# A change to a kernel

A Trainium2 kernel in raw Bass. Each change is traced through the code before it is run; then its result is given, and at the end why.

## The inputs

From the reference program:

~~~python
D_MODEL = 1024
BATCH = 1
SEQ = 256
DEPTH = 1
CHUNK = 64
N_META = 16
META_PAD = (CHUNK - N_META % CHUNK) % CHUNK
RMS_EPS = 1e-6
GLA_HEADS = 4
GLA_DK = D_MODEL // 8
GLA_DV = D_MODEL // 4
GLA_GATE_RANK = 16
GLA_GATE_NORM = 16.0
GLA_QK = GLA_HEADS * GLA_DK
GLA_VW = GLA_HEADS * GLA_DV
SSD_D_INNER = 2 * D_MODEL
SSD_HEADDIM = 64
SSD_HEADS = SSD_D_INNER // SSD_HEADDIM
SSD_GROUPS = 4
SSD_HPG = SSD_HEADS // SSD_GROUPS
SSD_STATE = 128
SSD_CONV = 4
SSD_BC = SSD_GROUPS * SSD_STATE
SSD_XBC = SSD_D_INNER + 2 * SSD_BC
PEER_HEADS = 8
PEER_N_KEYS = 128
PEER_N_EXPERTS = PEER_N_KEYS * PEER_N_KEYS
PEER_KEY_DIM = 256
PEER_HALF = PEER_KEY_DIM // 2
PEER_TOPK = 16
PEER_BLOCK = 256
IN_SPLITS = (GLA_QK, GLA_QK, GLA_VW, GLA_VW, GLA_GATE_RANK, SSD_D_INNER, SSD_XBC, SSD_HEADS, D_MODEL, D_MODEL)
IN_WIDTH = GLA_QK * 2 + GLA_VW * 2 + GLA_GATE_RANK + SSD_D_INNER + SSD_XBC + SSD_HEADS + 2 * D_MODEL
DEPTH_2 = 2
N_A_LAYERS = DEPTH_2 // 2
RET_HEADS = 4
def setup_inputs(seed=0):
    out = dict(first_inputs(seed))
    for name, value in second_inputs(seed + 1).items():
        if name != "x":
            out[name + "_2"] = value
    return out
def setup_inputs(seed=0):
    import zlib
    import numpy as np
    out = dict(_drawn_inputs(seed))
    spreads = {}
    factors = {'ret_norm_post_2': 3.301, 'kv_norm_2': 4.5, 'sb_norm_pre_2': 4.268, 'sb_norm_post_2': 4.96}
    for name, (base, spread) in spreads.items():
        noise = np.random.default_rng([zlib.crc32(name.encode()), seed]).standard_normal(out[name].shape)
        drawn = base * np.exp(spread * noise) if base else spread * noise
        out[name] = __import__('jax').numpy.asarray(drawn.astype(out[name].dtype))
    for name, factor in factors.items():
        out[name] = (out[name] * factor).astype(out[name].dtype)
    return out
~~~

## The kernel

This version passes the check below. Parts that the changes do not touch are left out, as marked.

~~~python
import math
from contextlib import ExitStack
import numpy as np
import concourse.bass as bass
from concourse import mybir
F32 = mybir.dt.float32
F32R = mybir.dt.float32r
U32 = mybir.dt.uint32
ALU = mybir.AluOpType
ACT = mybir.ActivationFunctionType
AX = mybir.AxisListType
D = 1024
NM = 16
TX = 256
T = NM + TX
NTOP = 16
EPS = 1e-6
CH = 1024
NR = 4
NS = 5
AHEAD = 4
# ... lines 22 to 27 stand in the diff
P_LNMIX, P_BGATE, P_GLAN, P_CONVW, P_CONVB, P_DTB, P_ALOG, P_SSDN = 0, 8, 12, 14, 110, 134, 135, 136
P_RPRE, P_KVN, P_SBN, P_FFN, P_FIN, P_GATE2 = 152, 160, 168, 176, 184, 192
NPAR = P_GATE2 + 512
B_FFN, B_FIN, B_RPOST, B_SPOST, B_D = 0, 1024, 2048, 3072, 4096
C_ID, C_SCAN, C_AHEAD, C_IOTA = 0, 128, 128 + 4 * T, 384 + 4 * T
# ... lines 33 to 37 left out
def gates_and_xs():
    at = [8240, 5136]
    out = []
    for which in GATES_XS:
        out.append(("T", "w_in", at[which], 1, 1024))
        at[which] += 128
    return out
def tile_order():
    return [
        ("T", "small", 0, 1, 1024), ("T", "w_in", 512, 4, 1024), ("T", "w_in", 0, 4, 1024), ("T", "w_in", 1024, 8, 1024),
        ("N", "w_in", 2048, 2, 1024),
        ("T", "w_in", 7184, 8, 1024), *gates_and_xs(),
        ("T", "w_up_gla", 0, 8, 1024),
        ("N", "w_in", 3088, 4, 1024),
# ... lines 52 to 59 stand in the diff
        ("N", "sb_w_out_2", 0, 2, 2048),
    ]
def chunk_plan():
# ... lines 63 to 65 left out
        group = 4 if kind == "T" and k > 1024 else 1
        chunks += [(kind, name, c0 + width * (g + i), kk, k) for g in range(0, n, group) for kk in range(k // rows)
                   for i in range(group)]
# ... lines 69 to 75 stand in the diff
EARLY, TILES, SLOTS = 9, 10, 17
SPARE_OF = (7, 7, 6, 4, 4, 5, 5, None, 0, 0, None)
EXTRA = [FIRST_PQ + NR + n for n in range(len(SPARE_OF))]
IN_RING = [i for i in range(len(KINDS)) if i not in EXTRA]
RING_AT = {i: n for n, i in enumerate(IN_RING)}
def last_of_pair(n):
    return PEER_END - 1 - (PEER_END - 1 - n) % NS
class Signal:
    def __init__(self, sem):
        self.sem, self.count, self.at = sem, 0, {}
    def up(self, *names):
        self.count += 1
        for name in names:
            self.at[name] = self.count
        return self.sem, 1
    def of(self, *names):
        return self.sem, max(self.at[name] for name in names)
# ... lines 93 to 95 left out
    def of(self, *names):
        return self.sem, max(self.at.get(name, 1) for name in names)
# ... lines 98 to 104 left out
        self.engine, self.seen = engine, {}
    def wait_ge(self, sem, value):
        if self.seen.get(sem.name, 0) < value:
            self.seen[sem.name] = value
            self.engine.wait_ge(sem, value)
PAUSE = ("pause",)
class Strand:
    def __init__(self, steps):
        self.steps, self.over = steps, False
    def go(self):
        for step in self.steps:
            if step is PAUSE:
                return
            yield step
        self.over = True
def order_of_work():
    done = set()
    at = {"split": 0, "next": 0, "limit": PEER_END, "bank": 0, "steps": 1, "banks": (0, 1, 2, 3)}
    sides, mid, late, pending, mixed = [], [], [], [], []
    def say(*step):
        done.add(step)
        return step
# ... lines 127 to 140 left out
    def split(i):
        if i < min(len(KINDS), at["limit"]) and i == at["split"]:
            at["split"] += 1
            yield say("split", i)
            if pending:
                yield say("extra", pending.pop(0))
    def next_chunk(kind):
        i = at["next"]
        assert KINDS[i] == kind, (i, kind)
        at["next"] = i + 1
        for n in range(at["split"], i + AHEAD + 1):
            yield from split(n)
# ... lines 153 to 179 left out
    def stream_N(what, blocks, kt, evict, ready=None):
        for blk in range(blocks):
            banks = [stream_bank(), stream_bank()]
            for kk in range(kt // 2):
                yield from next_chunk("N")
                i = at["next"] - 1
                for tt in range(2):
                    for k in range(2):
                        if ready:
                            yield from ready(2 * kk + k)
                        yield say("N", what, i, banks[tt], tt, 2 * kk + k, 2 * kk + k == kt - 1, k == 1)
                    if kk == kt // 2 - 1:
                        yield from evict(blk, tt, i, banks[tt])
                    if tt == 0:
                        yield from side_step(2)
                        yield from side_step(3)
                done.add(("used", i))
                yield from side_step()
# ... lines 198 to 234 left out
        for _ in range(4):
# ... lines 236 to 253 left out
        for _ in range(5):
# ... lines 255 to 303 left out
        for _ in range(5 if g else 8):
# ... lines 305 to 312 left out
        for _ in range(3):
            yield PAUSE
        yield say("ssd_state", g)
        for _ in range(2):
# ... lines 317 to 359 left out
        for _ in range(3 if g == 0 else 1):
# ... lines 361 to 442 left out
    def pq(f, i, b):
# ... lines 444 to 451 left out
    holds, slot_of = {}, {}
# ... lines 453 to 462 left out
    def gather(m):
        names = [j for j in range(SLOTS if m < LAST_WIDE else TILES) if slot_free(j)]
        if not names:
            return None
        j = min(names, key=lambda j: holds.get(j, -1))
        before = holds.get(j)
        slot_of[m], holds[j] = j, m
        return say("gather", m, j, before)
    def peer_side():
        for _ in range(2):
            yield from first_topk.go()
        ahead, n_ahead, m_next, waiting = first_topk, 0, 0, []
        def gathers(limit=256):
            nonlocal m_next
            while m_next < limit and (limit == 8 or ("top", m_next // 16, 3) in done):
                step = gather(m_next)
                if step is None:
                    return
                yield step
                m_next += 1
        def weighed():
            ms = waiting.pop(0)
            if len(ms) > 1 and ("weigh", *ms) not in done:
                yield say("weigh", *ms)
            for x in ms:
                yield ("sum", x, ms[0] if len(ms) > 1 else None)
                done.add(("expert", x))
# ... lines 490 to 493 left out
        for _ in range(4):
            yield PAUSE
        group, quiet, tile, fenced = [], [], None, False
# ... lines 497 to 509 stand in the diff
                        yield say("weigh", *ms)
            while waiting and ("scores", 14, 2) in done:
                yield from weighed()
            size = 4 if m < 228 else 2 if m < 248 else 1
            if len(group) == size:
                quiet.append(group)
                group = []
            behind = 1 if ("scores", 10, 2) in done else 3
            while quiet and (("scores", 14, 2) in done or quiet[0][-1] + behind <= m):
                ms = quiet.pop(0)
                yield say("gelu", *ms)
                waiting.append(ms)
# ... lines 522 to 524 left out
            if m < 8 or 12 <= m < 24 or m >= 24 and m % 3 == 0:
                h = n_ahead // 2
                if n_ahead < 16 and any((("scores", 2 * h + 1 - e, 1 + e) in done) for e in range(2)) and n_ahead <= m // 16 + 2:
                    yield from ahead.go()
                    if ahead.over:
                        n_ahead += 1
                        ahead = Strand(topk(n_ahead) if n_ahead < 16 else iter(()))
# ... lines 532 to 573 stand in the diff
            yield say("rope", held.pop(0))
    yield from stream_T("rope", range(16), rope)
    yield say("h_final")
# ... lines 577 to 583 left out
    def ret_side():
        for h in range(4):
            yield say("ret_scores", h)
            yield PAUSE
            while ("v", h) not in done:
# ... lines 589 to 596 left out
        for h in range(4):
            while ("v", 4 + h) not in done:
                yield PAUSE
            yield say("ret_gate", h)
            if h < 2:
                yield PAUSE
                yield PAUSE
# ... lines 604 to 616 stand in the diff
        yield from make("ret", min(16, k + 4))
    yield from stream_N("y1", 2, 16, plain("y1"), ready=ret_ready)
    first = [at["banks"][(at["bank"] + n) % 4] for n in range(1, 5)]
# ... lines 620 to 635 left out
    def key(f, i, b):
        yield say("key", f, i, b)
# ... lines 638 to 642 left out
    yield from stream_T("key", range(8), key)
    yield from side_all()
    def sb_side():
        def gating():
            for h in range(8):
                while ("v2", 4 + h // 2) not in done or ("sb_out", h) not in done:
# ... lines 649 to 698 left out
    def query(f, i, b):
        yield say("query_scale", f, i, b)
        done.add(("query", f))
    def v2(blk, tt, i, b):
# ... lines 703 to 705 left out
    def sg(blk, tt, i, b):
# ... lines 707 to 718 left out
    def y2(blk, tt, i, b):
# ... lines 720 to 724 left out
def build(nc, stream, par, rows, con1, con2, xin, xt, meta, subk, peer_uv, out):
    ctx = ExitStack()
    with ctx:
# ... lines 728 to 738 left out
        XH = in_slab("XH", 2 * NS * CH, XW)
        XL = in_slab("XL", 2 * NS * CH + XW, XW)
        C1 = sb("C1", [128, NC1])
        PAR = sb("PAR", [128, NPAR])
        SM = sb("SM", [128, 512])
        AR = sb("AR", [128, ARENA])
        ARR = nc.alloc_sbuf_tensor_at("ARR", [128, ARENA], F32R, offset=nc.sbuf_base - 4 * ARENA)
        ps = [ctx.enter_context(nc.psum_tensor(f"ps{i}", [128, 512], F32)) for i in range(8)]
        scr = nc.dram_tensor("scr", [2, 32, 128], F32).ap()
        ident = C1[:, C_ID:C_ID + 128]
# ... lines 749 to 802 left out
        H = place("H", 25600, 2048).rearrange("p (i d) -> p i d", i=2)
        MXH, MXL = ARR[:, 16848:16848 + 2048], ARR[:, 16848 + 2048:16848 + 4096]
# ... lines 805 to 808 left out
        S = [place(f"S{i}", 8192 + 2048 * i, 2048).rearrange("p (f k) -> p f k", f=16) for i in range(2)]
# ... lines 810 to 841 left out
        QR = place("QR", 4608, 4096).rearrange("p (f t) -> p f t", f=16)
# ... lines 843 to 845 left out
        RX = place("RX", 20992, 1536).rearrange("p (j t) -> p j t", j=6)
# ... lines 847 to 859 left out
        ret_at = [8 * TX + TX * f if f < 8 else TX * (f - 8) for f in range(16)]
        cos, sin = CS[:, 0:256], CS[:, 256:512]
        ntri, none = K2[:, E_NTRI:E_NTRI + 128], K2[:, E_NONE:E_NONE + 128]
        RH, SR = SM[:, 20:22], SM[:, 120:122]
# ... lines 864 to 878 left out
        def picks_of(ms):
            i, c = pick_of(ms[0])
            return i, slice(c, pick_of(ms[-1])[1] + 1)
        s_raw = [sem(f"tile_loaded{i}") for i in range(NR)]
# ... lines 883 to 892 left out
        def raw_count(i):
            return s_raw[RING_AT[i] % NR], 16 * (RING_AT[i] // NR + 1)
        def tensor_program(pe, hi, lo, prod, side, act, dve, pool):
            on = Passed(pe)
            free, slot_of, uses, summed = {}, {}, {}, {}
# ... lines 898 to 902 left out
            def bank(b):
                if free.get(b):
                    on.wait_ge(*free[b])
            def features(key, at, stride=TX, xh=XH, xl=XL):
                offset = at if isinstance(at, list) else [at + stride * k for k in range(16)]
                return lambda k, t0, n: (xh[:, offset[k] + t0:offset[k] + t0 + n], xl[:, offset[k] + t0:offset[k] + t0 + n], dve.of((key, k)))
            def from_wide(k, t0, n):
                xh, xl, c = wide_home("sb", k)
# ... lines 911 to 918 stand in the diff
                n = i - LAST["small"]
                if what == "qkv":
                    return (NM, TX) if 5 <= n < 9 else (0, T)
# ... lines 922 to 926 left out
            for step, *at in order_of_work():
                if step == "begin":
                    on.wait_ge(*dve.of("ones"))
                    for _ in range(WARMING):
# ... lines 931 to 938 left out
                elif step == "T":
# ... lines 940 to 942 left out
                    ws = slice(k % 8 * 128, k % 8 * 128 + 128)
                    if i == 0:
                        o, by = ps[b][:, 0:n], lambda j: slice(128 * j, 128 * j + 128)
# ... lines 946 to 949 left out
                        for j in (k - 2,) if k < 7 else (5, 6, 7):
                            if j >= 0:
                                _, low, ready = moving[what](j, t0, n)
# ... lines 953 to 1163 left out
                elif step == "h_turn":
# ... lines 1165 to 1169 left out
                    pe.transpose(ps[b][:, 128:256], H[:, 1, f], ident).then_inc(*side.up(("h_turn", k)))
# ... lines 1171 to 1174 left out
                elif step == "scores":
# ... lines 1176 to 1179 left out
                    on.wait_ge(*act.of(("pq", f0 + n - 1)))
# ... lines 1181 to 1190 left out
                elif step == "gather":
                    m, j, _ = at
                    slot_of[m], uses[j] = j, uses.get(j, 0) + 1
                    summed[m] = (s_uv[j], 16 * uses[j])
                elif step == "sum":
                    m, group = at
                    i, c = pick_of(m)
                    d, rows_in = DG[:, m % 4, :], slots[slot_of[m]][:, 1024:2048]
                    h, k = divmod(c, 16)
                    on.wait_ge(*(dve.of(("diagonal", m)) if group is None else act.of(("diagonal", m))))
# ... lines 1201 to 1206 left out
                            t.then_inc(*side.up("sum_half"))
                    t.then_inc(*side.up(("sum", m), ("sums", i)))
                elif step == "tile_add":
# ... lines 1210 to 1222 stand in the diff
                elif step == "tables":
                    on.wait_ge(*dve.of("table_roots"))
                    bank(6)
# ... lines 1226 to 1229 left out
                elif step == "vg":
                    blk, tt, i, b = at
                    free[b] = act.of(("vg", blk, tt))
                elif step == "ret_scores":
                    h, = at
                    b = 4 + h % 2
                    on.wait_ge(*dve.of(("rope", 4 + h)))
# ... lines 1237 to 1243 left out
                elif step == "ret_out":
# ... lines 1245 to 1247 left out
                    on.wait_ge(*act.of(("vg", h, 1)))
# ... lines 1249 to 1255 left out
                elif step in ("ret_x", "sb_x"):
                    f = at[0]
                    b = 4 + f % 4
                    on.wait_ge(*dve.of(("ret_gate", f // 4) if step == "ret_x" else ("sb_gate", f // 2)))
                    bank(b)
                    pe.transpose(ps[b][:, 0:128], ON[:, 0, 128 * f:128 * f + 128], ident)
                    pe.transpose(ps[b][:, 128:256], ON[:, 1, 128 * f:128 * f + 128], ident).then_inc(*side.up((step, f)))
# ... lines 1263 to 1266 left out
                elif step == "sb_post":
# ... lines 1268 to 1271 left out
                    on.wait_ge(*dve.of(("y2", 1, 0)))
# ... lines 1273 to 1283 left out
                elif step == "y_home":
                    k, b = at
                    on.wait_ge(*dve.of("ret_diagonals", ("y1", 1, 1)))
# ... lines 1287 to 1312 left out
                elif step == "sb_scores":
                    h, = at
                    b = 4 + 2 * (h % 2)
                    on.wait_ge(*dve.of(("two_keys", h // 2 * 2), ("query", h)))
# ... lines 1317 to 1341 left out
        def scalar_program(a, hi, lo, prod, side, act, dve, pool):
            on = Passed(a)
            slot_of, fence, exp_and_ln = {}, None, False
# ... lines 1345 to 1347 left out
            for step, *at in order_of_work():
# ... lines 1349 to 1384 left out
                elif step == "fence":
                    fence = side.of(("sum", at[0]))
# ... lines 1387 to 1467 left out
                elif step == "oT":
                    i, g = at
                    on.wait_ge(*side.of(("oT", i, g)))
                    a.activation(XH[:, 8 * T:].rearrange("p (j g t) -> p j g t", g=2, t=TX)[:, :, g, 128 * i:128 * i + 128],
                                 ps[4 + 3 * g][:, :].rearrange("p (j t) -> p j t", j=4), ACT.Copy,
                                 scale=par_(P_GLAN + g)).then_inc(*act.up(("oT", i, g)))
# ... lines 1474 to 1506 left out
                elif step == "abs":
# ... lines 1508 to 1510 left out
                    for r in range(4 * half, 4 * half + 4):
                        m = M[:, g % 2, i, r, :]
                        a.activation(m, m, ACT.Abs, bias=STN[:, i, 8 * g + r:8 * g + r + 1], scale=-1.0).then_inc(*act.up())
                elif step == "decay_exp":
                    g, = at
                    on.wait_ge(*act.now())
                    a.activation(M[:, g % 2, :, :, :], M[:, g % 2, :, :, :], ACT.Exp, scale=-1.0).then_inc(*act.up(("decay_exp", g)))
# ... lines 1518 to 1537 left out
                elif step == "yT":
# ... lines 1539 to 1541 left out
                    a.activation(XH[:, y_at[f]:y_at[f] + TX], ps[4 + f % 4][:, 0:TX], ACT.Copy, scale=par_(P_SSDN + f)).then_inc(*act.up(("yT", f)))
                elif step == "mix":
                    f, = at
                    on.wait_ge(*dve.of(("yb", f)))
                    a.activation(MXH[:, TX * f:TX * f + TX], GA[:, f, :], ACT.Copy, scale=0.5).then_inc(*act.up(("mix", f)))
                elif step == "out_add":
                    blk, tt, i, b = at
                    if blk == 0:
                        on.wait_ge(*dve.of(("out_add", 0, tt)))
                        a.activation(HN[:, tt, 0:512], H[:, tt, 0:512], ACT.Square, accum_out=SM[:, 24 + tt:25 + tt]).then_inc(*act.up())
                elif step == "h_turn":
                    k, = at
                    on.wait_ge(*side.of(("h_turn", k)))
                    on.wait_ge(*prod.of((LAST["yb"], 1)))
                    a.activation(XH[:, TX * k:TX * k + TX], ps[k % 4 + 4 * (1 - k // 4)][:, 0:TX], ACT.Copy,
                                 scale=par_(P_FFN + k)).then_inc(*act.up(("h_turn", k)))
# ... lines 1558 to 1563 left out
                elif step == "pq":
# ... lines 1565 to 1568 left out
                    a.copy(QT[:, f // 2 % 2, f % 2, :], ps[b][:, 0:TX]).then_inc(*act.up(("pq", f)))
                elif step == "scores":
# ... lines 1571 to 1576 left out
                    for i in range(2):
                        a.activation(S[i][:, f0:f0 + n, :],
                                     ps[b][:, 256 * i + 128 * j0:256 * i + 128 * (j0 + n)].rearrange("p (f k) -> p f k", f=n),
                                     ACT.Copy, scale=SM[:, 24 + i:25 + i]).then_inc(*act.up(*[("scores", f) for f in range(f0, f0 + n)]))
# ... lines 1581 to 1587 left out
                elif step == "gelu":
                    i, c = picks_of(at)
                    on.wait_ge(*dve.of(("dot", at[-1])))
                    a.activation(CC[:, i, c], AV[:, i, c], ACT.Gelu_apprx_tanh, scale=SM[:, 24 + i:25 + i]).then_inc(*act.up(("gelu", at[0])))
                elif step == "sum":
                    m, group = at
                    if group is not None:
                        i, c = pick_of(m)
                        on.wait_ge(*dve.of(("weigh", group)))
# ... lines 1597 to 1608 stand in the diff
                    on.wait_ge(*dve.of(("tile_add", i, half)))
                    on.wait_ge(*act.now())
                    a.activation(J, H[:, i, 512 * half:512 * half + 512], ACT.Square, accum_out=SM[:, c:c + 1]).then_inc(*act.up())
                elif step == "tile_square2":
                    i, half = at
                    c = 20 + 2 * half + i
                    on.wait_ge(*dve.of(("tile_gain", i, half)))
                    on.wait_ge(*act.now())
                    a.activation(J, HN[:, i, 512 * half:512 * half + 512], ACT.Square, accum_out=SM[:, c:c + 1]).then_inc(*act.up("tile_squares"))
                elif step == "mid_roots":
                    root("mid", SM[:, 16:20])
                elif step == "rx":
# ... lines 1621 to 1623 left out
                    if f >= 4:
                        on.wait_ge(*dve.of(("rope", f // 2 - 2)))
                    a.copy(RX[:, j, :], ps[b][:, 0:TX]).then_inc(*act.up(("rx", f)))
                elif step == "vg":
                    blk, tt, i, b = at
                    on.wait_ge(*prod.of((i, tt)))
                    on.wait_ge(*dve.of("roots_kept"))
                    if blk < 4:
                        a.activation(VN[:, tt, 512 * blk:512 * blk + 512], ps[b][:, :], ACT.Copy,
                                     scale=SR[:, tt:tt + 1]).then_inc(*act.up(("vg", blk, tt)))
                    else:
                        a.activation(SGR[:, tt, 512 * (blk - 4):512 * (blk - 4) + 512], ps[b][:, :], ACT.Silu,
                                     scale=SR[:, tt:tt + 1]).then_inc(*act.up(("vg", blk, tt)))
# ... lines 1637 to 1643 left out
                elif step == "ret_gate":
                    h, = at
                    on.wait_ge(*dve.of("ret_bias"))
                    for i in range(2):
                        n, o = 2 * h + i, ON[:, i, 512 * h:512 * h + 512]
                        on.wait_ge(*act.of(("ret_rows", h, i)))
                        a.activation(o, o, ACT.Identity, bias=SM[:, 112 + n:113 + n], scale=SM[:, 16 + n:17 + n]).then_inc(
                            *act.up(("ret_gate", h, i)))
                elif step in ("ret_x", "sb_x"):
                    f = at[0]
                    h, _, c = wide_home(step[:-2], f)
                    on.wait_ge(*side.of((step, f)))
                    if step == "ret_x" and f >= 8:
                        on.wait_ge(*prod.of((LAST["vg"], 1)))
                    elif step == "sb_x" and f < 8:
                        on.wait_ge(*prod.of((LAST["v2"], 1)))
                    elif step == "sb_x":
                        on.wait_ge(*side.of(("sb_sums", 7)))
                    a.activation(h[:, c:c + TX], ps[4 + f % 4][:, 0:TX], ACT.Copy).then_inc(*act.up((step, f)))
# ... lines 1663 to 1673 left out
                elif step == "y_home":
                    k, b = at
                    on.wait_ge(*side.of(("y_home", k)))
                    on.wait_ge(*prod.of((LAST["y1"], 1)))
                    a.activation(XH[:, TX * k:TX * k + TX], ps[b][:, 0:256], ACT.Copy, scale=par_(P_KVN + k)).then_inc(*act.up(("xkv", k)))
                elif step == "sb_feature":
                    k, b = at
                    on.wait_ge(*dve.of(("xkv", k)))
                    a.activation(XH[:, 8 * TX + TX * k:8 * TX + TX * k + TX], ps[b][:, 0:256], ACT.Copy,
                                 scale=par_(P_SBN + k)).then_inc(*act.up(("xsb", k)))
# ... lines 1684 to 1692 left out
                elif step == "key":
                    f, i, b = at
                    on.wait_ge(*prod.of((i, 1)))
                    a.copy(KS[:, f, :], ps[b][:, 0:TX]).then_inc(*act.up(("key", f)))
                elif step == "v2_copy":
# ... lines 1698 to 1700 left out
                    a.activation(VN[:, tt, 512 * blk:512 * blk + 512], ps[b][:, :], ACT.Copy, scale=RH[:, tt:tt + 1]).then_inc(
                        *act.up(("v2", blk, tt)))
                elif step == "sg":
# ... lines 1704 to 1706 left out
                    a.activation(SGR[:, tt, 512 * blk:512 * blk + 512], ps[b][:, :], ACT.Silu, scale=RH[:, tt:tt + 1]).then_inc(
# ... lines 1708 to 1742 left out
        def vector_program(v, hi, lo, prod, side, act, dve, pool):
            on = Passed(v)
            slot_of, landed, uses = {}, {}, {}
# ... lines 1746 to 1793 left out
            for step, *at in order_of_work():
# ... lines 1795 to 2056 left out
                elif step == "mix":
                    f, = at
                    t = slice(TX * f, TX * f + TX)
                    on.wait_ge(*act.of(("mix", f)))
                    v.scalar_tensor_tensor(MXL[:, t], GA[:, f, :], 0.5, MXH[:, t].bitcast(F32), ALU.mult, ALU.subtract).then_inc(
# ... lines 2062 to 2068 left out
                elif step == "h_turn":
                    k, = at
                    t = slice(TX * k, TX * k + TX)
                    on.wait_ge(*act.of(("h_turn", k)))
                    v.scalar_tensor_tensor(XL[:, t], ps[k % 4 + 4 * (1 - k // 4)][:, 0:TX], par_(P_FFN + k), XH[:, t].bitcast(F32), ALU.mult,
                                           ALU.subtract).then_inc(*dve.up(("h_turn", k)))
# ... lines 2075 to 2116 left out
                elif step == "rows_weighted":
                    on.wait_ge(s_rows, GAINS["ffn"])
                    for i in range(2):
                        v.tensor_tensor(HN[:, i, :], H[:, i, :], GW, ALU.mult).then_inc(*dve.up("rows_weighted"))
                elif step == "gather":
                    m, j, _ = at
                    slot_of[m], uses[j] = j, uses.get(j, 0) + 1
                    landed[m] = (s_uv[j], 16 * uses[j])
                elif step == "dot":
                    m, = at
                    i, c = pick_of(m)
                    u = slots[slot_of[m]][:, 0:1024]
# ... lines 2129 to 2136 left out
                elif step == "sum":
                    m, group = at
                    if group is None:
                        i, c = pick_of(m)
                        on.wait_ge(*act.of(("gelu", m)))
                        on.wait_ge(*side.of(("sum", m - 4)))
                        v.tensor_scalar(DG[:, m % 4, :], ident, CC[:, i, c:c + 1], WT[:, i, c:c + 1], ALU.mult, ALU.mult).then_inc(
                            *dve.up(("diagonal", m)))
                elif step == "tables_in":
                    v.tensor_tensor(SM[:, 32:40], par_(P_FIN, 8), par_(P_RPRE, 8), ALU.mult).then_inc(*dve.up("final_gain"))
                elif step == "tile_add":
                    i, half = at
# ... lines 2149 to 2160 stand in the diff
                    on.wait_ge(s_rows, GAINS["final"])
                    on.wait_ge(*dve.of(("tile_add", i, half)))
                    v.tensor_tensor(HN[:, i, c], H[:, i, c], gfin[:, c], ALU.mult).then_inc(*dve.up(("tile_gain", i, half)))
                elif step == "mid_roots":
# ... lines 2165 to 2179 left out
                    v.tensor_tensor(rr, SM[:, 16:18], r2, ALU.mult).then_inc(*dve.up("mid_roots"))
# ... lines 2181 to 2184 left out
                elif step == "tables":
                    on.wait_ge(*side.of("tables"))
                    on.wait_ge(s_cs, 16)
                    for j in range(2):
                        c = slice(256 * j, 256 * j + 256)
                        v.tensor_tensor(CS[:, c], CS[:, c], ps[6][:, 0:256], ALU.mult).then_inc(*dve.up("tables"))
                elif step == "rope":
                    f, = at
                    j = 2 * (f // 2 % 2) + f % 2
                    x1, x2, t1, t2, y1, y2 = RX[:, j - 1, :], RX[:, j, :], RX[:, 4, :], RX[:, 5, :], QR[:, f - 1, :], QR[:, f, :]
# ... lines 2195 to 2197 left out
                    v.tensor_tensor(y1, x1, cos, ALU.mult).then_inc(*dve.up())
                    v.tensor_tensor(t2, x1, sin, ALU.mult).then_inc(*dve.up())
                    v.tensor_tensor(y2, x2, cos, ALU.mult).then_inc(*dve.up())
                    on.wait_ge(*dve.now())
                    v.tensor_tensor(y1, y1, t1, ALU.subtract).then_inc(*dve.up())
                    v.tensor_tensor(y2, y2, t2, ALU.add).then_inc(*dve.up(("rope", f // 2)))
                elif step == "h_final":
                    on.wait_ge(*dve.of("mid_roots"))
# ... lines 2206 to 2211 stand in the diff
                    on.wait_ge(*side.of(("ret_scores", h)))
                    if h >= 2:
                        on.wait_ge(*side.of(("ret_out", h - 2)))
# ... lines 2215 to 2232 left out
                elif step == "ret_gate":
                    h, = at
                    for i in range(2):
                        o = ON[:, i, 512 * h:512 * h + 512]
                        on.wait_ge(*act.of(("ret_gate", h, i), ("vg", 4 + h, 1)))
                        v.tensor_tensor(o, o, SGR[:, i, 512 * h:512 * h + 512], ALU.mult).then_inc(*dve.up(("ret_gate", h)))
                elif step in ("ret_x", "sb_x"):
# ... lines 2240 to 2242 left out
                    v.tensor_tensor(l[:, c:c + TX], ps[4 + f % 4][:, 0:TX], h[:, c:c + TX].bitcast(F32), ALU.subtract).then_inc(
                        *dve.up((step, f)))
                elif step in ("y1", "y2"):
# ... lines 2246 to 2254 left out
                    on.wait_ge(s_rows, GAINS["ret_post" if step == "y1" else "sb_post"])
                    v.tensor_tensor((YR if step == "y1" else YS)[:, tt, c], ps[b][:, :], GR[:, c], ALU.mult).then_inc(*dve.up((step, blk, tt)))
# ... lines 2257 to 2262 left out
                elif step == "y_home":
                    k, b = at
                    t = slice(TX * k, TX * k + TX)
                    on.wait_ge(*act.of(("xkv", k)))
                    v.scalar_tensor_tensor(XL[:, t], ps[b][:, 0:256], par_(P_KVN + k), XH[:, t].bitcast(F32), ALU.mult, ALU.subtract).then_inc(
                        *dve.up(("xkv", k)))
                elif step == "sb_feature":
# ... lines 2270 to 2272 left out
                    v.scalar_tensor_tensor(XL[:, t], ps[b][:, 0:256], par_(P_SBN + k), XH[:, t].bitcast(F32), ALU.mult, ALU.subtract).then_inc(
                        *dve.up(("xsb", k)))
                elif step == "ret_post":
                    on.wait_ge(*side.of("h_home"))
                    for half in range(2):
                        for i in range(2):
                            c = slice(512 * half, 512 * half + 512)
                            v.scalar_tensor_tensor(H[:, i, c], YR[:, i, c], SM[:, 24 + i:25 + i], H[:, i, c], ALU.mult, ALU.add).then_inc(
# ... lines 2281 to 2292 left out
                elif step == "query_scale":
# ... lines 2294 to 2296 left out
                    v.scalar_tensor_tensor(QS[:, f, :], ps[b][:, 0:TX], 128.0 ** -0.5, RB, ALU.mult, ALU.mult).then_inc(*dve.up(("query", f)))
                elif step == "two_keys":
                    h, = at
                    ks = KS[:, h:h + 2, :]
                    on.wait_ge(*act.of(("key", h + 1)))
# ... lines 2302 to 2324 left out
                elif step == "sb_gate":
                    h, = at
                    on.wait_ge(*act.of(("sb_out", h), ("sg", h // 2, 1)))
# ... lines 2328 to 2333 left out
                elif step == "sb_post":
                    on.wait_ge(*dve.now())
                    for half in range(2):
                        c = slice(512 * half, 512 * half + 512)
                        v.scalar_tensor_tensor(OUT[:, 1, c], YS[:, 1, c], SM[:, 25:26], H[:, 1, c], ALU.mult, ALU.add).then_inc(*dve.up(("out", half)))
        def pool_program(g, hi, lo, prod, side, act, dve, pool):
            on = Passed(g)
            uses = {}
            for step, *at in order_of_work():
                if step == "gather":
# ... lines 2344 to 2346 left out
                    if before is not None:
                        on.wait_ge(*side.of(("sum", before)))
# ... lines 2349 to 2353 left out
                    elif j < TILES:
                        on.wait_ge(*side.of(("scores", 15)))
                    elif j < TILES + NS:
                        on.wait_ge(*prod.of((last_of_pair(j - TILES), 1)))
                    else:
                        on.wait_ge(*prod.of((PEER_END - 1, 1)))
                    uses[j] = uses.get(j, 0) + 1
# ... lines 2361 to 2367 stand in the diff
                        on.wait_ge(*lo.of(IN_RING[n - NR]))
                    if held:
                        on.wait_ge(*held)
                    sp.dma_start(raw[n % NR][:, :], stream[IN_RING[n]]).then_inc(s_raw[n % NR], 16)
            uses = {}
            for step, *at in order_of_work():
                if step == "begin":
                    half = 8 + 4 * T
                    load(0)
                    sp.dma_start(XT[:, 0:half], xt[:, 0:half]).then_inc(s_xt[0], 16)
                    sp.dma_start(XT[:, half:8 + 8 * T], xt[:, half:8 + 8 * T]).then_inc(s_xt[1], 16)
                    for n in range(1, NR):
                        load(n)
                    sp.dma_start(HX[:, 0, :], x_tiles[:, 0, :]).then_inc(s_x0, 16)
                    sp.dma_start(HX[:, 1, :], x_tiles[:, 1, :]).then_inc(s_x1, 16)
                    sp.dma_start(HX[0:16, 2, :], meta).then_inc(s_meta, 16)
# ... lines 2384 to 2390 stand in the diff
                        sp.dma_start(C1[:, 128:NC1], con1[:, 128:NC1]).then_inc(s_par, 16)
                elif step == "extra":
                    i, = at
                    on.wait_ge(*prod.of((LAST["yb"], 1)))
                    if i in (EXTRA[7], EXTRA[10]):
                        on.wait_ge(*dve.of(("mix", 7)))
# ... lines 2397 to 2412 left out
                elif step == "h_in":
                    on.wait_ge(*side.of(("xs_turn", 3, 1)))
                    sp.dma_start(H[:, :, :], x_tiles).then_inc(s_h, 16)
                elif step == "gain_in":
                    on.wait_ge(*dve.of(("yb", 7)))
                    sp.dma_start(GW, rows[0:1, B_FFN:B_FFN + 1024].broadcast_to([128, 1024])).then_inc(s_rows, 16)
                    on.wait_ge(*dve.of(("mix", 7)))
                    sp.dma_start(SUBK, subk).then_inc(s_subk, 16)
                elif step == "gather":
                    m, j, _ = at
# ... lines 2423 to 2430 stand in the diff
                    on.wait_ge(*dve.of(("picks", 15)))
                    sp.dma_start(gfin, rows[0:1, B_FIN:B_FIN + 1024].broadcast_to([128, 1024])).then_inc(s_rows, 16)
                elif step == "con2_in":
                    on.wait_ge(*side.of(("sum", 255)))
                    on.wait_ge(*dve.of(("tile_gain", 1, 1)))
# ... lines 2436 to 2443 left out
                elif step == "sb_post":
                    for half in range(2):
                        for i in range(2):
                            f = slice(512 * half, 512 * half + 512)
# ... lines 2448 to 2451 left out
        counts = [Counted(s) for s in sems.values()]
# ... lines 2453 to 2455 left out
        for counted in counts:
            signals.append(Signal(counted.sem))
# ... lines 2458 to 2503 left out
    both = np.concatenate([np.asarray(inp["meta_tokens"]), np.asarray(inp["x"])[0]], axis=0)
# ... lines 2505 to 2519 left out
    half = np.arange(128, dtype=np.float32)
# ... lines 2521 to 2527 left out
        at = E_RET + 384 * h
# ... lines 2529 to 2562 left out
~~~

## The check

Each version is built for the chip and then run in the instruction-level simulator with its race detector on. The run must end, and the outputs must be finite and agree with the reference within bounds. A version can fail by a data race, a semaphore race, a deadlock, NaN or inf, wrong values, a read of memory that it has not written, or a refusal by the build. The simulator fills memory that was never written with NaN and refuses most reads of bytes that still belong to an earlier tile.

## Change 1, to the kernel above

~~~diff
--- before.py
+++ after.py
@@ -22,6 +22,8 @@
 XW = 8 * T + 8 * TX
 ARENA = 27648
 LAST_WIDE = 240
+TURNED = ((4, 5, 6, 7, 4, 5, 6, 7), (4, 5, 6, 7, 2, 3, 4, 5))
+COLUMN = ([slice(0, 128)] * 4 + [slice(128, 256)] * 4, [slice(0, 128)] * 8)
 WARMING = 11
 NEG = -3.0e38
 EXP_AND_LN = "natural_log_exp_and_others"
@@ -52,8 +54,8 @@
         ("T", "w_up_ssd", 0, 8, 2048),
         ("N", "w_out", 0, 2, 1024),
         ("T", "peer_w_q", 0, 16, 1024),
-        ("T", "ret_w_in_2", 0, 16, 1024),
-        ("N", "ret_w_in_2", 2048, 8, 1024),
+        ("N", "ret_w_in_2", 2048, 1, 1024), ("T", "ret_w_in_2", 0, 16, 1024),
+        ("N", "ret_w_in_2", 2560, 7, 1024),
         ("N", "ret_w_out_2", 0, 2, 2048),
         ("T", "w_kv_2", 0, 8, 1024), ("T", "sb_w_in_2", 0, 8, 1024),
         ("N", "w_kv_2", 1024, 4, 1024), ("N", "sb_w_in_2", 1024, 4, 1024),
@@ -69,7 +71,7 @@
     return chunks
 PEER_END = next(n for n, c in enumerate(chunk_plan()) if c[1] == "ret_w_in_2")
 STREAMS = [("small", 1), ("k", 4), ("q", 4), ("v", 8), ("g", 8), ("bc", 8), ("gx", 32), ("ya", 8), ("z", 16), ("yb", 16), ("out", 8),
-           ("pq", 16), ("rope", 16), ("vg", 32), ("y1", 16), ("key", 8), ("query", 8), ("v2", 16), ("sg", 16), ("y2", 16)]
+           ("pq", 16), ("vg0", 4), ("rope", 16), ("vg", 28), ("y1", 16), ("key", 8), ("query", 8), ("v2", 16), ("sg", 16), ("y2", 16)]
 LAST = {name: sum(n for _, n in STREAMS[:i + 1]) - 1 for i, (name, _) in enumerate(STREAMS)}
 KINDS = [c[0] for c in chunk_plan()]
 FIRST_PQ = LAST["out"] + 1
@@ -497,13 +499,14 @@
         for m in range(256):
             yield say("dot", m)
             group.append(m)
-            if m_next == 256 and m >= LAST_WIDE + 3 and m % 2:
+            if m >= LAST_WIDE + 2 and m % 2 == 0 and at["split"] < PEER_END + NR:
                 if not fenced:
                     fenced = True
                     yield say("fence", max(x for x, j in slot_of.items() if TILES <= j < TILES + NS))
                     at["limit"] = len(KINDS)
-                if at["split"] < PEER_END + NR:
-                    yield from split(at["split"])
+                yield from split(at["split"])
+            if m_next == 256 and ("hold",) not in done:
+                yield say("hold")
             if ("scores", 14, 2) not in done:
                 for ms in waiting:
                     if ("weigh", *ms) not in done:
@@ -532,42 +535,82 @@
             if n_ahead == 16 and ("tables_in",) not in done:
                 yield say("tables_in")
             if m == LAST_WIDE + 1:
-                tile = Strand(finish_tile(0, max(x for x, j in slot_of.items() if j >= TILES + NS)))
+                tile = Strand(first_tile(max(x for x, j in slot_of.items() if j >= TILES + NS)))
             if m >= LAST_WIDE + 1:
                 yield from tile.go()
             yield PAUSE
         yield PAUSE
-    def finish_tile(i, low):
+    def values(c, tt):
+        for k in range(2):
+            yield say("N", "vg" if tt else "vg0", PEER_END + c, tt, tt, 2 * c + k, 2 * c + k == 7, k == 1)
+    def squares(i, between=()):
         for half in range(2):
-            yield say("tile_add", i, half)
-            yield PAUSE
-        if i:
-            for k in range(8):
-                yield say("tile_turn", k, low)
+            yield from between[half] if between else ()
+            yield say("tile_square", i, half)
+            yield PAUSE
         for half in range(2):
-            yield say("tile_square", i, half)
-            yield PAUSE
+            yield from between[2 + half] if between else ()
+            yield say("tile_gain", i, half)
+            yield PAUSE
+            yield say("tile_square2", i, half)
+    def first_tile(low):
         for half in range(2):
-            yield say("tile_gain", i, half)
-            yield PAUSE
-            yield say("tile_square2", i, half)
+            yield say("tile_add", 0, half)
+        yield PAUSE
+        for k in range(8):
+            yield say("tile_turn", 0, k, low)
+        yield PAUSE
+        yield PAUSE
+        for k in range(4):
+            yield say("tile_turned", 0, k, low)
+        yield from values(0, 0)
+        yield PAUSE
+        for k in range(4, 8):
+            yield say("tile_turned", 0, k, low)
+        yield from values(1, 0)
+        yield PAUSE
+        yield PAUSE
+        yield from values(2, 0)
+        yield PAUSE
+        yield PAUSE
+        yield from values(3, 0)
+        yield PAUSE
+        yield from squares(0)
+    def last_tile(low):
+        def second_values(c):
+            yield from next_chunk("N")
+            yield from values(c, 1)
+            done.add(("used", PEER_END + c))
+        for half in range(2):
+            yield say("tile_add", 1, half)
+        for k in range(8):
+            yield say("tile_turn", 1, k, low)
+            yield say("tile_turned", 1, k, low)
+        yield from squares(1, [second_values(c) for c in range(4)])
     at["banks"], at["steps"] = (4, 5), 1
     yield from stream_T("pq", range(16), pq)
     yield say("scores", 14, 2)
     yield from side_all()
-    tile = Strand(finish_tile(1, max(x for x, j in slot_of.items() if j >= TILES + NS)))
+    tile = Strand(last_tile(max(x for x, j in slot_of.items() if j >= TILES + NS)))
     while not tile.over:
         yield from tile.go()
     at["banks"] = (4, 5, 7)
     yield say("con2_in")
     yield say("mid_roots")
+    yield say("roots_kept")
     held = []
+    def vg(blk, tt, i, b):
+        yield say("vg", blk, tt, i, b)
+        if tt:
+            done.add(("v", blk))
     def rope(f, i, b):
         yield say("rx", f, i, b)
         if f % 2:
             held.append(f)
         if f == 1:
             yield say("table_diagonals")
+            for tt in range(2):
+                yield from vg(0, tt, PEER_END + 3, tt)
         if f == 3:
             yield say("tables")
         while f >= 3 and held:
@@ -604,13 +647,10 @@
                 for f in range(4 * h, 4 * h + 4):
                     yield from make("ret", f + 1)
                     yield PAUSE
-    def vg(blk, tt, i, b):
-        yield say("vg", blk, tt, i, b)
-        if tt:
-            done.add(("v", blk))
+    def vg_later(blk, tt, i, b):
+        yield from vg(blk + 1, tt, i, b)
     side(ret_side())
-    yield say("roots_kept")
-    yield from stream_N("vg", 8, 8, vg)
+    yield from stream_N("vg", 7, 8, vg_later)
     yield from side_all()
     yield say("post_in", 0)
     def ret_ready(k):
@@ -911,8 +951,8 @@
                 return xh[:, c + t0:c + t0 + n], xl[:, c + t0:c + t0 + n], dve.of(("sb_x", k))
             x, raw_x = features("low_x", 0, T), features("raw_x", 0, T, XH0, XL0)
             moving = {"qkv": raw_x, "g": raw_x, "conv": x, "gx": x, "z": x, "ya": features("o_x", 8 * T), "yb": features("yT", y_at),
-                      "out": features("mix", 0, TX, MXH, MXL), "pq": features("h_turn", 0), "rope": features("tile_turn", 0),
-                      "vg": features("tile_turn", 0), "y1": features("ret_x", ret_at), "key": features("xkv", 0),
+                      "out": features("mix", 0, TX, MXH, MXL), "pq": features("h_turn", 0), "rope": features("tile_turned1", 0),
+                      "vg0": features("tile_turned0", 0), "vg": features("tile_turned1", 0), "y1": features("ret_x", ret_at), "key": features("xkv", 0),
                       "query": features("xsb", 8 * TX), "v2": features("xkv", 0), "sg": features("xsb", 8 * TX), "y2": from_wide}
             consumer = {}
             def columns_of(what, i):
@@ -1210,13 +1250,13 @@
                     i, half = at
                     free[2 * i + half] = dve.of(("tile_add", i, half))
                 elif step == "tile_turn":
-                    k, _ = at
-                    b, f = 4 + k if k < 4 else k - 4, slice(128 * k, 128 * k + 128)
-                    on.wait_ge(*dve.of(("tile_add", 1, k // 4)))
-                    bank(b)
-                    pe.transpose(ps[b][:, 0:128], H[:, 0, f], ident)
-                    pe.transpose(ps[b][:, 128:256], H[:, 1, f], ident).then_inc(*side.up(("tile_turn", k)))
-                    free[b] = dve.of(("tile_turn", k))
+                    i, k, _ = at
+                    b, f = TURNED[i][k], slice(128 * k, 128 * k + 128)
+                    on.wait_ge(*dve.of(("tile_add", i, k // 4)))
+                    if i or k < 4:
+                        bank(b)
+                    pe.transpose(ps[b][:, COLUMN[i][k]], H[:, i, f], ident).then_inc(*side.up((f"tile_turn{i}", k)))
+                    free[b] = dve.of((f"tile_turned{i}", k))
                 elif step == "rx":
                     f, i, b = at
                     free[b] = act.of(("rx", f))
@@ -1597,12 +1637,13 @@
                         if m >= 4:
                             on.wait_ge(*side.of(("sum", m - 4)))
                         a.activation(DG[:, m % 4, :], ident, ACT.Copy, scale=CC[:, i, c:c + 1]).then_inc(*act.up(("diagonal", m)))
-                elif step == "tile_turn":
-                    k, low = at
-                    on.wait_ge(*side.of(("tile_turn", k), ("sum", low)))
+                elif step == "tile_turned":
+                    i, k, low = at
+                    t = TX * k + 128 * i
+                    on.wait_ge(*side.of((f"tile_turn{i}", k), ("sum", low)))
                     on.wait_ge(*dve.of("final_gain"))
-                    a.activation(XH[:, TX * k:TX * k + TX], ps[4 + k if k < 4 else k - 4][:, 0:TX], ACT.Copy,
-                                 scale=SM[:, 32 + k:33 + k]).then_inc(*act.up(("tile_turn", k)))
+                    a.activation(XH[:, t:t + 128], ps[TURNED[i][k]][:, COLUMN[i][k]], ACT.Copy,
+                                 scale=SM[:, 32 + k:33 + k]).then_inc(*act.up((f"tile_turned{i}", k)))
                 elif step == "tile_square":
                     i, half = at
                     c = 16 + 2 * half + i
@@ -2149,12 +2190,12 @@
                     h = H[:, i, 512 * half:512 * half + 512]
                     on.wait_ge(*(side.of(("sum", 239)) if i == 0 else side.of(("sum", 255)) if half else side.of("sum_half")))
                     v.tensor_tensor(h, h, ps[2 * i + half][:, :], ALU.add).then_inc(*dve.up(("tile_add", i, half)))
-                elif step == "tile_turn":
-                    k, _ = at
-                    t = slice(TX * k, TX * k + TX)
-                    on.wait_ge(*act.of(("tile_turn", k)))
-                    v.scalar_tensor_tensor(XL[:, t], ps[4 + k if k < 4 else k - 4][:, 0:TX], SM[:, 32 + k:33 + k], XH[:, t].bitcast(F32),
-                                           ALU.mult, ALU.subtract).then_inc(*dve.up(("tile_turn", k)))
+                elif step == "tile_turned":
+                    i, k, _ = at
+                    t = slice(TX * k + 128 * i, TX * k + 128 * i + 128)
+                    on.wait_ge(*act.of((f"tile_turned{i}", k)))
+                    v.scalar_tensor_tensor(XL[:, t], ps[TURNED[i][k]][:, COLUMN[i][k]], SM[:, 32 + k:33 + k], XH[:, t].bitcast(F32),
+                                           ALU.mult, ALU.subtract).then_inc(*dve.up((f"tile_turned{i}", k)))
                 elif step == "tile_gain":
                     i, half = at
                     c = slice(512 * half, 512 * half + 512)
@@ -2206,6 +2247,7 @@
                     for i in range(2):
                         v.scalar_tensor_tensor(H[:, i, :], H[:, i, :], SM[:, 16 + i:17 + i], gfin, ALU.mult, ALU.mult).then_inc(*dve.up("h_final"))
                 elif step == "roots_kept":
+                    on.wait_ge(*dve.of("mid_roots"))
                     v.tensor_copy(SR, SM[:, 20:22]).then_inc(*dve.up("roots_kept"))
                 elif step == "ret_scores":
                     h, = at
@@ -2361,7 +2403,7 @@
                     g.indirect_dma_start(slots[j], None, peer_uv, bass.IndirectOffsetOnAxis(ap=IDX[:, i, c:c + 1], axis=0)).then_inc(s_uv[j], 16)
         def sync_program(sp, hi, lo, prod, side, act, dve, pool):
             on = Passed(sp)
-            held = None
+            held, put_off = None, []
             def load(n):
                 if n < len(IN_RING):
                     if n >= NR:
@@ -2384,7 +2426,9 @@
                     sp.dma_start(C1[:, 0:128], con1[:, 0:128]).then_inc(s_con1, 16)
                 elif step == "split":
                     i, = at
-                    if i in RING_AT:
+                    if i >= PEER_END and held is None:
+                        put_off.append(RING_AT[i] + NR)
+                    elif i in RING_AT:
                         load(RING_AT[i] + NR)
                     if i == 3:
                         sp.dma_start(PAR[:, :], par).then_inc(s_par, 16)
@@ -2423,8 +2467,10 @@
                     uses[j] = uses.get(j, 0) + 1
                     if m == 255:
                         final_gather = (s_uv[j], 16 * uses[j])
-                elif step == "fence":
+                elif step == "hold":
                     held = final_gather
+                    for n in put_off:
+                        load(n)
                 elif step == "tables_in":
                     on.wait_ge(*side.of(("scores", 15)))
                     sp.dma_start(CS, con2[:, E_COS:E_COS + 512]).then_inc(s_cs, 16)
~~~

### Trace

1. Hunks in order.
 - `TURNED` and `COLUMN`: new tables of PSUM banks and columns for the transposes of each tile.
 - `tile_order` and `STREAMS`: one 512-wide N block (four chunks) moves ahead of the 16 rope chunks as "vg0"; "vg" drops to 28.
 - Peer loop: split and fence start at m=242 on even m; a new step "hold" appears.
 - `finish_tile` becomes `first_tile` and `last_tile`, with `values` matmuls into banks 0 and 1.
 - `roots_kept` moves ahead of the rope stream; block 0 of vg is evicted at f == 1.
 - `moving`: keys become tile_turned0 and tile_turned1.
 - PE, ACT and DVE: the turn is split per tile, 128 columns each. DVE `roots_kept` gains a wait.
 - Sync: loads for splits at or past PEER_END are put off until "hold".

2. Do the chunk counts agree? The N block at column 2048 has k=1024, two k-tiles per chunk, so 4 chunks. Then come 16 rope chunks and 7*4=28. `("vg0", 4), ("rope", 16), ("vg", 28)` matches. `PEER_END` finds the first "ret_w_in_2" chunk, now N, and `second_values` calls `next_chunk("N")` four times, so the kind assertion holds. `vg_later` passes `blk + 1`, so blocks 1 to 7 follow block 0.

3. Are weights split before `values(c, 0)` uses them? `first_tile` starts at m=241: tile_add at 241, turns at 242, a pause at 243, `values(0, 0)` at 244, `values(1, 0)` at 245, `values(2, 0)` at 247, `values(3, 0)` at 249. Splits come at m=242, 244, 246 and 248, early in each iteration. Each split precedes its use. The bound `at["split"] < PEER_END + NR` stops at four, giving four of NS=5 pair slots. `next_chunk` in `last_tile` then splits PEER_END+4 into the fifth. PEER_END+5 reuses the slot of PEER_END, after `values(0, 1)` has been issued, so its second-half signal is earlier in program order.

4. Can a gather still land in the pair slots? Slots 10 to 16 are allowed only for `m < LAST_WIDE`, that is gathers up to 239. At m=242, dot 242 has been issued, so gather 242 has too, and no later gather is wide. The fence names a sum no later than 239. Sums 238 and 239 form a group issued at m=239. The fence target therefore precedes the wait.

5. Ring loads: can they deadlock? The ring holds pq 0 to 3, pq 15, then PEER_END onward, since `EXTRA` takes pq 4 to 14. Splits of pq 1, 2, 3 and 15 load PEER_END to PEER_END+3; all are below PEER_END and not put off. The put-off loads start with PEER_END+4. "hold" appears once `m_next == 256`, at the latest after dot 255, and `final_gather` is set by gather 255 before it. `load` waits on the lo signal of the split, said earlier. Loads leave in ascending order. No cycle follows from these lines.

6. `tile_turned` on ACT waits on `final_gain`, written by DVE in `tables_in`, which is said when `n_ahead == 16`. Could it come after m=244? Gather 240 needs ("top", 15, 3), and dot 240 needs that gather; the ten ordinary slots put it several m earlier. The strand ends at its next visit, on an m divisible by 3. The topk lines are left out, but the step should fall before 244.

7. XH and XL destinations: bytes `TX*k + 128*i`, 128 wide, overlie the wide slots 15 and 16. ACT waits on `("sum", low)`, the last use of them; those gathers themselves waited for `prod.of((PEER_END - 1, 1))`, so pq has finished reading. DVE's XL write follows ACT. Tile 1's columns are disjoint from tile 0's, so vg0 matmuls on tt=0 do not meet them.

8. Rope reads both halves but waits only on tile_turned1. DVE raises tile_turned0 earlier on the same counter, so the larger value covers both. vg0 needs tile 0 alone: t0=0 with key tile_turned0. That operand is covered.

9. Banks 0 and 1: `values` writes bank tt. `free[0]` and `free[1]` come from tile_add 0, said at m=241. Tile 1 sums use `ps[2 * i + half]`, banks 2 and 3. Rope uses (4, 5, 7) and `tables` uses 6, so the values stay untouched until vg at f == 1. ACT there waits on `prod.of((PEER_END+3, tt))`, the last k pair of both. The `N` body that tests `bank` is left out.

10. Banks of the turns. For tile 1, `if i or k < 4: bank(b)` waits on every turn: k=4 and 5 use banks 2 and 3, freed by tile_add 1; k=6 on bank 4 waits for tile_turned1 0. For tile 0, k=0 writes bank 4 columns 0:128 and k=4 writes 128:256 with no bank wait. Can ACT read columns 0:128 while PE writes 128:256? ACT waits on `side.of(("tile_turn0", 0), ("sum", low))`; `low` is at most 239, before the turns. At m=243 ACT's diagonals 242 and 243 wait on sums 238 and 239, also before. So no printed wait orders turn 4 before the read for k=0. The bytes are disjoint. The Trainium skill's PSUM page says two engines in one bank and quadrant at the same time collide even at disjoint columns. In issue order, though, the eight transposes go together at m=242 and the first read comes two experts later, behind ACT diagonals that wait for weigh and dot of 242 and 243. An actual overlap would need PE to stall between adjacent transposes; turn 4 needs only `tile_add` half 1, one DVE add after half 0. The exposure is real in the ordering and unlikely in time.

11. `roots_kept` now runs right after mid_roots, with `on.wait_ge(*dve.of("mid_roots"))` covering the read of SM[:, 20:22]. ACT's vg therefore no longer waits behind `h_final` or the rope steps, and VN block 0 is written during rope. Is VN over gfin, CS or RX? RX (20992 to 22528), QR (4608 to 8704) and H (25600 on) are printed; VN, gfin and CS are left out. QR's end to RX's start is 12288 columns, just the size of VN, ON and SGR together, which suggests VN clears RX and QR. CS and gfin stay open, and nothing printed shows an overlap.

12. Lesser reads: tile_turn reads H[:, 0] after tile_add, and h_final rewrites H only after the turned chain. Each new operand is legal: fp32 transposes into PSUM, one PSUM input per DVE instruction.

13. Weighing: no count, name or slot fails. The riskiest new access is the unfenced second transpose in banks 4 to 7, which a bank-level check of ordering alone would report; disjoint columns and the gap from m=242 to 244 make a real meeting unlikely. The early VN write is second. The forecast is a pass, with a data race as the main alternative.

Verdict before the run: it passes the check (chance of passing: 60 in 100).

### Result

The version failed with a data race.

~~~text
PsumBankConflict: PSUM bank conflict (core 0): Activation READ(ps4) and the earlier PE WRITE(ps4) both use PSUM bank 4, partitions 0-31, and nothing orders them: the earlier instruction is PE instruction #3563 and engine Activation is only synchronized with PE instructions through #3559.
Prior Instruction I-4979 :  PE Matmult wait:S[dve_done]>=1135 out=[dt.float32@ps4_set+128:[[512, 128], [1, 128]]] in=[dt.float32@C1_set:[[1488, 128], [1, 128]], dt.float32@AR_set+26112:[[27648, 128], [1, 128]]] start_tensor_calc=True stop_tensor_calc=True is_transpose=True tile_size=(128, 128) tile_position=(0, 0)  update:S[pe_side_done]++1
Current Instruction I-9017 : ACT Activation wait:S[pe_side_done]>=346 out=[dt.float32r@XH_59_set:[[4224, 128], [1, 128]]] in=[dt.float32@ps4_set:[[512, 128], [1, 128]], 0, dt.float32@SM_set+32:[[512, 128], [1, 1]], 0] func=ActivationFunctionType.Copy  update:S[act_done]++1
~~~

## Trying a fix

Step 10 found this: PE #3563 is turn 4 (H at AR+26112, ps4+128); the Activation reads turn 0's columns, waiting for pe_side_done 346, only through #3559. ACT must await turn k+4; for k >= 4 it should also await DVE's earlier read of that bank.

~~~diff
--- before.py
+++ after.py
@@ -1641,5 +1641,7 @@
                     i, k, low = at
                     t = TX * k + 128 * i
-                    on.wait_ge(*side.of((f"tile_turn{i}", k), ("sum", low)))
+                    on.wait_ge(*side.of((f"tile_turn{i}", k if i else k % 4 + 4), ("sum", low)))
+                    if i == 0 and k >= 4:
+                        on.wait_ge(*dve.of(("tile_turned0", k - 4)))
                     on.wait_ge(*dve.of("final_gain"))
                     a.activation(XH[:, t:t + 128], ps[TURNED[i][k]][:, COLUMN[i][k]], ACT.Copy,
~~~

Each ACT read of tile 0 now follows both transposes of its bank, and the DVE read follows ACT. ACT's second read stays out of that bank until the first DVE read ends already because ACT's gelu of 244 and 245, said before it at m=245, waits for dot 245, which DVE issues after that read; the extra DVE wait adds nothing. Turns 4 to 7 need only tile_add, and DVE's first four copies need only ACT's first four, so no cycle arises. No count changes. The early VN write, whose place is left out, could still expose another fault; a pass is more likely. Chance of passing: 76 in 100.

The patched version passed the check.

The run confirms that the race is gone and the waits complete; the patched version was not run on a chip. The patch cures the fault: ACT's first read of each bank now waits for that bank's second transpose, while turns into the other banks may still run beside it. No run tested the DVE wait alone. The forecast's "Turns 4 to 7 need only tile_add" omits the bank waits of turns 0 to 3, ahead of them in PE's queue; these add no cycle.

## Why change 1 failed

The deciding rule, from the Trainium skill's PSUM page and the message, is order per bank and quadrant, whatever the columns. The replaced code raised `tile_turn` on the second transpose into a bank, so ACT's wait covered both writes. On a chip an actual overlap raises `PSUM_COLLISION` and mostly gives the reader wrong data; whether the two would meet in time was not run.

The trace in hindsight. Step 10 found the pair and wrote that "no printed wait orders turn 4 before the read for k=0", then set it aside as "unlikely in time"; step 13 repeated this and forecast a pass. The assumption was that distance in issue order counts as order. The check has a race detector, and step 13 itself said that "a bank-level check of ordering alone would report" this access.

The timing argument was also weak. Step 10 said that an overlap "would need PE to stall between adjacent transposes", which is false: ACT's wait on PE for k=0 is met by turn 0, so if PE reaches the turns late, ACT is released with turns 1 to 4 still to come and no stall is needed. The second DVE add that step 10 named is not the danger, since DVE raises the weigh of 242 and 243 after that add, and ACT's diagonals wait for that weigh; that these diagonals come before the read is step 10's account, and lines that are left out decide it. The two pauses in `first_tile` only place steps in each engine's program. Step 10's ACT diagonals wait, by its own count, on sums before the turns.

Step 10 also did not ask about ACT's read for k=4 beside DVE's read for k=0, in the same bank. The failing message does not report that pair.

Step 7 calls `TX*k + 128*i` bytes; these are element columns.

Step 11's suspicion, the early VN write that step 13 ranked second, concerns lines that stand unchanged in the patched version, whose run reported no fault there.

To carry over. When two transposes that shared one completion increment are split into separate signals but still share a PSUM bank, check that every read by another engine is ordered against every write to that bank and quadrant, disjoint columns included: either the read waits for the write, or the write waits for the read. A gap in issue order closes nothing.
